# A change to a kernel

A Trainium2 kernel in Tile for eight cores. Each change is traced through the code before it is run; then its result is given, and at the end why.

## The inputs

From the reference program:

~~~python
D_MODEL = 1024
BATCH = 1
SEQ = 2048
DEPTH = 2
GRID_W = 64
CTX_LEN = 256
BRANCH_W = D_MODEL // 4
D_MIX = 4 * BRANCH_W
MLA_V_DIM = 64
MLA_HEADS = BRANCH_W // MLA_V_DIM
MLA_NOPE_DIM = 64
MLA_ROPE_DIM = 32
MLA_QK_DIM = MLA_NOPE_DIM + MLA_ROPE_DIM
MLA_Q_RANK = 192
MLA_KV_RANK = 128
GQA_HEAD_DIM = 64
GQA_HEADS = BRANCH_W // GQA_HEAD_DIM
GQA_KV_HEADS = GQA_HEADS // 2
CHUNK = 128
CM_GROUPS = 4
CM_GDIM = BRANCH_W // CM_GROUPS
FNET_GROUPS = 4
Q_BLOCK = 128
ROPE_THETA = 10000.0
EPS = 1e-6
IN_SPLITS = (
    MLA_Q_RANK, MLA_KV_RANK, MLA_ROPE_DIM, BRANCH_W,
    GQA_HEADS * GQA_HEAD_DIM, GQA_KV_HEADS * GQA_HEAD_DIM, GQA_KV_HEADS * GQA_HEAD_DIM, BRANCH_W,
    BRANCH_W, BRANCH_W, BRANCH_W,
    BRANCH_W, BRANCH_W,
)
IN_WIDTH = sum(IN_SPLITS)
SPLIT_IDX = tuple(sum(IN_SPLITS[: i + 1]) for i in range(len(IN_SPLITS) - 1))
kernel_name = "hybrid_parallel_groups_mla_gqa_gmlp_fnet_dit"
_drawn_inputs = setup_float32
def setup_float32(seed: int = 0) -> dict:
    key = jax.random.key(0)
    ks = jax.random.split(key, 24)
    f32 = jnp.float32
    def nrm(k, shape, scale):
        return jax.random.normal(k, shape, f32) * scale
    def gain(k, shape):
        return 1.0 + 0.02 * jax.random.normal(k, shape, f32)
    L, D = DEPTH, D_MODEL
    return {
        "x": nrm(ks[0], (BATCH, SEQ, D), 1.0),
        "c": nrm(ks[1], (BATCH, D), 1.0),
        "ctx": nrm(ks[2], (BATCH, CTX_LEN, D), 1.0),
        "c_ctx": nrm(ks[3], (D,), 1.0),
        "norm_g": gain(ks[4], (L, D)),
        "w_mod": nrm(ks[5], (L, D, 3 * D), 0.5 * D ** -0.5),
        "b_mod": nrm(ks[6], (L, 3 * D), 0.02),
        "w_in": nrm(ks[7], (L, D, IN_WIDTH), D ** -0.5),
        "mla_q_norm": gain(ks[8], (L, MLA_Q_RANK)),
        "mla_w_uq": nrm(ks[9], (L, MLA_Q_RANK, MLA_HEADS * MLA_QK_DIM), MLA_Q_RANK ** -0.5),
        "mla_kv_norm": gain(ks[10], (L, MLA_KV_RANK)),
        "mla_w_ukv": nrm(ks[11], (L, MLA_KV_RANK, MLA_HEADS * (MLA_NOPE_DIM + MLA_V_DIM)), MLA_KV_RANK ** -0.5),
        "mla_qn": gain(ks[12], (L, MLA_QK_DIM)),
        "mla_kn": gain(ks[13], (L, MLA_QK_DIM)),
        "gqa_qn": gain(ks[14], (L, GQA_HEAD_DIM)),
        "gqa_kn": gain(ks[15], (L, GQA_HEAD_DIM)),
        "cm_ln_g": gain(ks[16], (L, BRANCH_W)),
        "cm_ln_b": nrm(ks[17], (L, BRANCH_W), 0.02),
        "cm_w_s": nrm(ks[18], (L, CM_GROUPS, CHUNK, CHUNK), CHUNK ** -0.5),
        "cm_b_s": gain(ks[19], (L, CM_GROUPS, CHUNK)),
        "fnet_w": nrm(ks[20], (L, BRANCH_W, BRANCH_W), BRANCH_W ** -0.5),
        "w_out": nrm(ks[21], (L, D_MIX, D), D_MIX ** -0.5),
    }
def setup_float32(seed=0):
    import zlib
    import numpy as np
    out = dict(_drawn_inputs(seed))
    spreads = {}
    factors = {'ctx': 8.0,
     'c_ctx': 8.0,
     'norm_g': 7.781,
     'b_mod': 2.866,
     'mla_q_norm': 21.376,
     'mla_w_uq': 5.269,
     'mla_kv_norm': 24.051,
     'mla_qn': 8.0,
     'mla_kn': 8.0,
     'gqa_qn': 8.0,
     'gqa_kn': 8.0,
     'cm_ln_g': 8.0,
     'cm_ln_b': 8.0,
     'cm_b_s': 8.0}
    for name, (base, spread) in spreads.items():
        noise = np.random.default_rng([zlib.crc32(name.encode()), seed]).standard_normal(out[name].shape)
        drawn = base * np.exp(spread * noise) if base else spread * noise
        out[name] = __import__('jax').numpy.asarray(drawn.astype(out[name].dtype))
    for name, factor in factors.items():
        out[name] = (out[name] * factor).astype(out[name].dtype)
    return out
def setup_inputs():
    return {k: jnp.asarray(v).astype(jnp.bfloat16) for k, v in setup_float32(0).items()}
~~~

## The kernel

This version passes the check below. Parts that the changes do not touch are left out, as marked.

~~~python
import contextlib
import numpy as np
import ml_dtypes
import concourse.bass as bass
from concourse import mybir
from concourse.libnrt import PhysicalAddress
from concourse.replica_groups import get_dma_mask_from_physical, logical_to_physical_core_id
BF = mybir.dt.bfloat16
F32 = mybir.dt.float32
HF = mybir.dt.float16
ALU = mybir.AluOpType
ACTF = mybir.ActivationFunctionType
AX = mybir.AxisListType
EPS = 1e-6
AXES = ("core_a", "core_b", "hbm")
GRP = [list(range(8))]
NT = 288
VW = 646
# ... lines 19 to 34 left out
def _consts():
# ... lines 36 to 60 left out
    cc = np.kron(np.eye(2), np.cos(ang)) * (0.5 / 8)
# ... lines 62 to 65 left out
def _rope_tabs():
    def tab(d, pos):
# ... lines 68 to 75 left out
    for r in range(8):
        p = np.arange(256 * r, 256 * r + 256)
        row, col = p // 64, p % 64
# ... lines 79 to 95 left out
        for par in range(2):
# ... lines 97 to 105 left out
def kernel(tc, ins, outs):
    nc = tc.nc
    ins = {k: v[tuple(slice(None) for _ in v.shape)] for k, v in ins.items()}
# ... lines 109 to 114 left out
    df_d = nc.inline_tensor(df_np, name="dftx")
# ... lines 116 to 120 left out
    def D(t):
        return t[:] if not isinstance(t, bass.AP) else t
    with (
        tc.sbuf_pool(name="cst", bufs=1) as cst,
        tc.psum_pool(name="ps", bufs=1) as ps,
        contextlib.ExitStack() as es,
    ):
        st_es = contextlib.ExitStack()
# ... lines 129 to 138 stand in the diff
        xk = cst.tile([96, 6, NT], HF, name="xk")
        xv = cst.tile([128, 2, VW], BF, name="xv")
# ... lines 141 to 154 stand in the diff
        dma(out=vc0[8:16, :], in_=ins["c_ctx"].rearrange("(k p) -> k p", p=128))
        cb = cst.tile([128, ncb], BF, name="cbs")
        dma(out=cb[:], in_=cb_d[:])
        wmt = cst.tile([128, 2 * 8 * 384 + 768], BF, name="wm", tag="Vall")
        wm = wmt[:, 0:6144].rearrange("p (l k c) -> p l k c", l=2, k=8)
        dma(out=wm[:, 0], in_=ins["w_mod"][0].rearrange("(k p) c -> p k c", p=128))
        bm = wmt[0:2, 6144:6912].rearrange("p (l c) -> p l c", l=2)
        dma(out=bm, in_=ins["b_mod"].partition_broadcast(2))
        xin = st.tile([128, 2, 1024], BF, name="xin")
        dma(out=xin[:], in_=ins["x"][0].rearrange("(h p) d -> p h d", p=128))
        cin = st.tile([32, 1024], BF, name="cin")
        dma(out=cin[:], in_=ins["ctx"][0])
# ... lines 167 to 171 left out
        WG = {"w0": (0, 352), "w1": (608, 512), "w2": (2144, 256), "w3": (352, 256), "w4": (1120, 1024), "w5": (2400, 256)}
        def load_w(l, names, W):
            for nm in names:
                c0, n = WG[nm]
# ... lines 176 to 189 left out
        def load_fw(l, W):
            fw = cst.tile([128, 2, 256], BF, name=f"fw_{l}", tag="fw")
            dma(out=fw[:], in_=ins["fnet_w"][l].rearrange("(k p) c -> p k c", p=128))
            W["fw"] = fw
        def load_wo(l):
            wo = cst.tile([128, 8, 1024], BF, name=f"wo_{l}", tag="w4")
            dma(out=wo[:], in_=ins["w_out"][l].rearrange("(k p) c -> p k c", p=128))
            return wo
        W0, mix = {}, {}
        load_w(0, ["w0"], W0)
        def C(nm, n, p=128, p_lo=0):
            return cb[p_lo:p, off[nm] : off[nm] + n]
        ident = C("ident", 128)
# ... lines 203 to 209 stand in the diff
        ce = st.tile([128, 16], F32, name="ce")
        nc.scalar.activation(ce[:], vcc[:], ACTF.Exp, scale=-1.0)
        nc.vector.tensor_scalar_add(ce[:], ce[:], 1.0)
        nc.vector.reciprocal(ce[:], ce[:])
        cs = cst.tile([128, 2, 8], HF, name="cs")
        nc.vector.tensor_mul(cs[:].rearrange("p a k -> p (a k)"), ce[:], vcc[:])
        mods = cst.tile([2, 2, 384], F32, name="mods")
        modc = cst.tile([128, 2, 24, 2], F32, name="modc")
        Amod = cst.tile([128, 2, 2, 8], F32, name="Amod")
        vc_ = cst.tile([128, 64], F32, name="vcols")
        def mod_vec(l):
            mp = A()
# ... lines 222 to 230 left out
        def mod_send(l):
            dst = modall if l == 0 else Modd
            with tc.collective(replica_groups=GRP, shared_outs=[dst[:]], sems=1) as cc:
                (recv,) = cc.sems
                inc = cc.remote_dma_broadcast_einops(dst[:], mods[:, l, :], remote_sem=recv, repeat="R p f -> S p R f")
                cc.wait_inc(recv, inc, acquire=[dst[:]])
# ... lines 237 to 255 left out
        pdma(out=vr[32:34, 0:64], in_=ins["mla_kv_norm"][:, 64:128])
        pdma(out=vr[34:36, :], in_=ins["mla_q_norm"][:, 0:128])
        pdma(out=vr[36:38, 0:64], in_=ins["mla_q_norm"][:, 128:192])
        pdma(out=vr[38:40, 0:96], in_=ins["mla_qn"][:, :])
        pdma(out=vr[40:42, 0:96], in_=ins["mla_kn"][:, :])
        for o in (0, 64):
            pdma(out=vr[42:44, o : o + 64], in_=ins["gqa_qn"][:, :])
            pdma(out=vr[44:46, o : o + 64], in_=ins["gqa_kn"][:, :])
        load_w(0, ["w1"], W0)
        tabg = cst.tile([128, 2, NT], F32, name="tabgs")
        dma(out=tabg[:], in_=tg_d[bass.ds(pid, 1), :, :].rearrange("o p (a t) -> (o p) a t", a=2))
        tabm = cst.tile([96, 2, NT], F32, name="tabms")
# ... lines 268 to 274 stand in the diff
                    nc.tensor.transpose(out=tpx[:, kk, h * 128 : h * 128 + 128], in_=xin[:, h, k * 128 : k * 128 + 128], identity=ident)
                nc.tensor.transpose(out=tpx[:, kk, 256:288], in_=cin[:, k * 128 : k * 128 + 128], identity=C("ident", 32, 32))
            if k2 % 2:
# ... lines 278 to 284 stand in the diff
        dma(out=wm[:, 1], in_=ins["w_mod"][1].rearrange("(k p) c -> p k c", p=128))
        Kall = cst.tile([128, 8, 6, NT], HF, name="Kall", tag="Kall")
        Call = nc.dram_tensor("Call", [32, 8, VW + 256], BF, kind="Internal")
        load_w(0, ["w2", "w4"], W0)
        dma(out=Kall[96:128].rearrange("p r h t -> p (r h t)"), in_=ki_d[:])
        lng = cst.tile([128, 2, 256], BF, name="lng")
        dma(out=lng[:], in_=ins["cm_ln_g"].partition_broadcast(128))
        lnb = cst.tile([128, 2, 256], BF, name="lnb")
        dma(out=lnb[:], in_=ins["cm_ln_b"].partition_broadcast(128))
        p0 = (pid % 4) * 32
        cbs = cst.tile([1, 8, 128], BF, name="cbsr")
        dma(out=cbs[:], in_=ins["cm_b_s"].rearrange("l g p -> (l g p)").unsqueeze(0).rearrange("o (a p) -> o a p", p=128))
        cbc = cst.tile([1, 4, 32], BF, name="cbcr")
# ... lines 298 to 305 stand in the diff
        wk = es.enter_context(tc.sbuf_pool(name="wk", bufs=2, reuse_waits="tile"))
        cws = wk.tile([128, 8, 128], BF, name="cws", tag="t10", bufs=1)
        dma(out=cws[:], in_=ins["cm_w_s"].rearrange("l g p q -> p (l g) q"))
        cwc = wk.tile([32, 4, 128], BF, name="cwc", tag="att", bufs=1)
        dma(out=cwc[:], in_=ins["cm_w_s"][0, :, bass.ds(p0, 32), :].rearrange("g p q -> p g q"))
# ... lines 311 to 322 stand in the diff
            hot_np = np.zeros((8, 128, 2), np.float32)
            for r in range(8):
                hot_np[r, :, r // 4] = 1
            hot_d = nc.inline_tensor(hot_np, name="hot")
            hot = wk.tile([128, 2], F32, name="hots", bufs=1)
            dma(out=hot[:], in_=hot_d[bass.ds(pid, 1), :, :].rearrange("o p a -> (o p) a"))
            wsTn = cst.tile([128, 2, 4, 32], BF, name="wsTn")
            for n in range(2):
                nc.vector.tensor_scalar(wsTn[:, n, :, :], wsTc[:], hot[:, n : n + 1], None, op0=ALU.mult)
            return wsT, wsTn
        ET = mybir.EngineType
        norm = {}
        def sumsq(k):
            sq = wk.tile([128, NT], BF, name="sqx", tag="sqx", bufs=2)
            nc.scalar.activation(sq[:], xT[:, k, :], ACTF.Square)
# ... lines 338 to 344 stand in the diff
            sumsq_mm(k)
        def layer(l, W):
            last = l == 1
            NQ = 256 if last else NT
# ... lines 349 to 352 left out
            gq = cst.tile([128, 2], F32, name=f"gq{l}", tag="gq")
# ... lines 354 to 358 left out
            hx = wk.tile([128, 8, NT], HF, name="hx", tag="hx", bufs=1)
            def proj(dst, w, c0, M, n=NT):
                for k in range(8):
                    nc.tensor.matmul(dst, lhsT=w[:, k, c0 : c0 + M], rhs=hx[:, k, 0:n], start=k == 0, stop=k == 7)
            pA = A()
            pBC = MM()
            for k in range(8):
# ... lines 366 to 368 left out
                Ac, sc_ = Amod[:, l, 1, k : k + 1], modc[:, l, k, 1:2]
                nc.scalar.activation(hx[:, k, 0:256], tx[:, 0:256], ACTF.Identity, bias=sx, scale=Ax)
                nc.gpsimd.tensor_scalar(hx[:, k, 256:288], tx[:, 256:288], Ac, sc_, op0=ALU.mult, op1=ALU.add)
                for dst, w, c0, M in ((pBC[:, 0:NT], "w0", 128, 128), (pBC[0:96, 512 : 512 + NT], "w0", 256, 96), (pA[:, 0:NT], "w0", 0, 128)):
# ... lines 373 to 379 stand in the diff
                    nc.vector.scalar_tensor_tensor(out=tab[:, i, :, 0:n], in0=s, scalar=gain, in1=tabx[:, i, 0:n].unsqueeze(1).broadcast_to([P, m, n]), op0=ALU.mult, op1=ALU.mult)
                return g
            def hn_n(g):
                P, m, n = g["P"], g["m"], g["n"]
                g["rs"] = wk.tile([P, m, NT], F32, name="rs_", tag="rs_", bufs=2)
                for j in range(m):
                    p = A()
                    nc.tensor.matmul(p[:, 0:n], lhsT=C("ones", 128, P) if P == 96 else C("oblk", 128), rhs=g["sq"][:, j, 0:n], start=True, stop=True)
                    nc.scalar.activation(g["rs"][:, j, 0:n], p[0:P, 0:n], ACTF.Ln, bias=EPS, scale=1.0 / (96 if P == 96 else 64))
                nc.scalar.activation(g["rs"][:, :, 0:n], g["rs"][:, :, 0:n], ACTF.Exp, scale=-0.5)
            def hn_r(g, out):
                P, m, n, tab = g["P"], g["m"], g["n"], g["tab"]
                rot = MM()[0:P, :].rearrange("p (m t) -> p m t", m=2)
                for j in range(m):
                    nc.tensor.matmul(rot[:, j, 0:n], lhsT=C("ident", P, P), rhs=tab[:, 0, j, 0:n], start=True, stop=False)
# ... lines 395 to 428 left out
                    nc.tensor.matmul(p[0:tn, 256:384], lhsT=hx[:, k, t0 : t0 + tn], rhs=W["w1"][:, k, 384:512], start=k == 0, stop=k == 7)
# ... lines 430 to 439 left out
                    nc.tensor.matmul(p[0:tn, 0:256], lhsT=hx[:, k, t0 : t0 + tn], rhs=W["w4"][:, k, 512:768], start=k == 0, stop=k == 7)
# ... lines 441 to 455 left out
                    nc.tensor.matmul(p[64:96, j * 512 : j * 512 + NT], lhsT=cb[64:96, off["ident"] + 64 : off["ident"] + 96], rhs=kr[64:96, :], start=True, stop=True)
# ... lines 457 to 476 left out
            nc.scalar.activation(sqcq[:, 0, 0:NQ], cqs[:, 0, 0:NQ], ACTF.Square)
            nc.scalar.activation(sqcq[0:64, 1, 0:NQ], cqs[0:64, 1, 0:NQ], ACTF.Square)
            tok_v(2)
            if not last:
                tok_f(2)
                tok_vn(2)
            if not last:
# ... lines 484 to 498 stand in the diff
            vcx = wk.tile([128, 2, VW + 256], BF, name="vcx", tag="vcx", bufs=1)
            for i in range(4):
                nc.gpsimd.dma_start(out=vcx[32 * i : 32 * i + 32, :, :], in_=Call[:].rearrange("p (n i) c -> p n i c", i=4)[:, :, i, :])
            sscq = A()
            nc.tensor.matmul(sscq[:, 0:NQ], lhsT=ones, rhs=sqcq[:, 0, 0:NQ], start=True, stop=False)
            nc.tensor.matmul(sscq[:, 0:NQ], lhsT=C("ones", 128, 64), rhs=sqcq[0:64, 1, 0:NQ], start=False, stop=True)
            rcq = wk.tile([128, NT], F32, name="rcq", tag="rkv", bufs=1)
            nc.scalar.activation(rcq[:, 0:NQ], sscq[:, 0:NQ], ACTF.Ln, bias=EPS, scale=1.0 / 192)
            nc.scalar.activation(rcq[:, 0:NQ], rcq[:, 0:NQ], ACTF.Exp, scale=-0.5)
# ... lines 508 to 516 stand in the diff
                    h = h0 + j
                    nc.tensor.matmul(p[0:96, j * 512 : j * 512 + NQ], lhsT=W["uq"][:, 0, h * 96 : h * 96 + 96], rhs=cqn[:, 0, 0:NQ], start=True, stop=False)
                    nc.tensor.matmul(p[0:96, j * 512 : j * 512 + NQ], lhsT=W["uq"][0:64, 1, h * 96 : h * 96 + 96], rhs=cqn[0:64, 1, 0:NQ], start=False, stop=True)
                return hn_s(96, 2, NQ, gq[0:96, 0:1], tabm, p[0:96, :].rearrange("p (m t) -> p m t", m=2)[:, :, 0:NQ])
            def q2_s():
                p = MM()
                for j in range(2):
                    proj(p[:, j * 512 : j * 512 + NQ], W["w1"], 128 * j, 128, NQ)
                return hn_s(128, 2, NQ, gq[:, 1:2], tabg, p[:].rearrange("p (m t) -> p m t", m=2)[:, :, 0:NQ])
            def out_q1(h0):
                return lambda t1, rr: nc.vector.tensor_mul(qm[0:96, h0 : h0 + 2, 0:NQ], t1, rr)
# ... lines 528 to 539 left out
                nc.tensor.matmul(p[:, 0:256], lhsT=C("cc", 128), rhs=W["fw"][:, i, :], start=True, stop=True)
# ... lines 541 to 550 left out
            gq2 = q2_s()
            hn_r(gqb, out_q1(2))
            hn_n(gq2)
            u_step(1)
# ... lines 555 to 566 stand in the diff
            def cm(j):
                wsT = mix["w"][0]
                p = A()
                for half in range(2):
                    for gg in range(2):
                        g = 2 * j + gg
                        o = p[64 * gg : 64 * gg + 64, half * 128 : half * 128 + 128]
                        nc.tensor.matmul(o, lhsT=vn[:, half, g * 64 : g * 64 + 64], rhs=wsT[:, l * 4 + g, :], start=True, stop=False)
                        nc.tensor.matmul(o, lhsT=C("ones", 64, 1), rhs=cbs[:, l * 4 + g, :], start=False, stop=True)
                us = wk.tile([128, NT], BF, name="us", tag="us")
                nc.vector.scalar_tensor_tensor(out=us[:, 0:256], in0=p[:, 0:256], scalar=0.5, in1=uT[:, j, 0:256], op0=ALU.mult, op1=ALU.mult)
                nc.vector.tensor_mul(yT[:, 4 + j, 0:256], us[:, 0:256], G[:, 4 + j, 0:256])
            def mixw():
                mix["w"] = token_mix()
            def vx(kt):
                R, half = kt // 2, kt % 2
                return Vall[:, R, half * VW : half * VW + VW]
            def kvh(h):
                return h if h < 4 else 4 + (h - 4) // 2
            def k_pass2(h, kt):
                if kt < 16:
                    R, half = kt // 2, kt % 2
                    return Kall[:, R, kvh(h), half * 128 : half * 128 + 128]
                n = kt - 16
                return Kc[:, kvh(h), n * 128 : n * 128 + 128]
            def qa(h):
                return (qm[:, h, :], 96) if h < 4 else (qg[:, h - 4, :], 64)
            def vh(h, kt):
                o = kvh(h) * 65
# ... lines 596 to 649 stand in the diff
            FE = wk.tile([128, 4, 2, 256], BF, name="FE", tag="hx", bufs=1)
            AB = wk.tile([128, 2, 2, 256], BF, name="AB", tag="t10", bufs=1)
# ... lines 652 to 669 stand in the diff
                for ct in range(2):
                    for m in range(2):
                        nc.tensor.matmul(p[:, 0:256], lhsT=M12[:, ct, m, j * 128 : j * 128 + 128], rhs=AB[:, ct, m, :], start=i == 0, stop=i == 3)
                        i += 1
                nc.vector.tensor_mul(yT[:, 6 + j, 0:256], p[:, 0:256], G[:, 6 + j, 0:256])
            cx = {}
            def ctx_s1(hb):
                p = A()
                for i in range(4):
                    h = 4 * hb + i
                    q, P = qa(h)
                    nc.tensor.matmul(p[32 * i : 32 * i + 32, 0:256], lhsT=q[:, 256:288], rhs=Kc[:, kvh(h), :], start=True, stop=True)
                cx[hb] = wk.tile([128, 1], HF, name="nmc", tag="nm")
                nc.vector.tensor_reduce(cx[hb][:], p[:, 0:256], axis=AX.X, op=ALU.max, negate=True)
            def ctx_row(hb):
                rowp = A()
                P = 96 if hb == 0 else 64
                nc.tensor.matmul(rowp[P : P + 1, 0:128], lhsT=cx[hb][:], rhs=ident, start=True, stop=True)
                dst = (qm if hb == 0 else qg)[P : P + 1, :, 256:288]
                nc.vector.tensor_copy(dst, rowp[P : P + 1, 0:128].rearrange("p (h t) -> p h t", h=4))
            def ctx_s2():
                p = A()
                for h in range(8):
                    q, P = qa(h)
# ... lines 694 to 696 left out
                cx["pt"] = wk.tile([128, 16, 32], BF, name="ptc", tag="ptc", bufs=1)
                nc.scalar.activation(cx["pt"][:], p[:].rearrange("p (a b) -> p a b", b=32), ACTF.Exp)
                cx["att"] = wk.tile([32, 512], BF, name="attc", tag="attc", bufs=1)
            def ctx_pv(hb):
                pvc = A()
                pvv = pvc[0:32, 0:260].rearrange("p (h c) -> p h c", c=65)
                for i in range(4):
                    h = 4 * hb + i
                    for n in range(2):
                        nc.tensor.matmul(pvv[:, i, :], lhsT=cx["pt"][:, h * 2 + n, :], rhs=vh(h, 16 + n), start=n == 0, stop=n == 1)
                rec = wk.tile([32, 4, 1], F32, name="recc", tag="recc")
# ... lines 708 to 714 stand in the diff
            def ctx_cm(j):
                p = A()
                for gg in range(2):
                    g = 2 * j + gg
                    o = p[64 * gg : 64 * gg + 64, 0:32]
                    for n in range(2):
                        nc.tensor.matmul(o, lhsT=vcx[:, n, VW + g * 64 : VW + 64 + g * 64], rhs=mix["w"][1][:, n, g, :], start=n == 0, stop=False)
                    nc.tensor.matmul(o, lhsT=C("ones", 64, 1), rhs=cbc[:, g, :], start=False, stop=True)
                us = wk.tile([128, NT], BF, name="us", tag="us")
                nc.vector.scalar_tensor_tensor(out=us[:, 0:32], in0=p[:, 0:32], scalar=0.5, in1=uT[:, j, 256:288], op0=ALU.mult, op1=ALU.mult)
                nc.vector.tensor_mul(yT[:, 4 + j, 256:288], us[:, 0:32], G[:, 4 + j, 256:288])
            def ctx_f1():
                cx["AB"] = wk.tile([128, 2, 64], BF, name="ABc", tag="ABc", bufs=1)
                p = A()
                for ct in range(2):
                    for kt in range(2):
                        nc.tensor.matmul(p[:, ct * 64 : ct * 64 + 64], lhsT=vcx[:, kt, 390 + ct * 128 : 518 + ct * 128], rhs=dfc[:, kt, :], start=kt == 0, stop=kt == 1)
                nc.vector.tensor_copy(cx["AB"][:].rearrange("p a b -> p (a b)"), p[:, 0:128])
            def ctx_f2():
                p = A()
                for j in range(2):
                    i = 0
                    for ct in range(2):
                        for m in range(2):
# ... lines 739 to 800 stand in the diff
                if not last:
                    nc.vector.scalar_tensor_tensor(out=xT[:, d, 256:288], in0=p[:, 256:288], scalar=modc[:, l, 16 + d, 1:2], in1=xT[:, d, 256:288], op0=ALU.mult, op1=ALU.add)
                    sumsq(d)
                    if d:
                        sumsq_mm(d - 1)
                        if d == 7:
                            sumsq_mm(7)
                elif d % 2 == 0 and d:
# ... lines 809 to 825 stand in the diff
        oB = cst.tile([128, 8, 512], BF, name="oB", tag="Vall")
        land = [oA[:, 0], oA[:, 1], oA[:, 2], oB[:]]
        with tc.collective(replica_groups=GRP, shared_outs=[oA[:], oB[:]], sems=4) as cc:
            for arm in tc.SwitchCoreId([ET.Pool, ET.SP]):
# ... lines 830 to 832 left out
                for i in range(4):
                    cc.remote_dma(land[i][:, me, :], xtm[i][:].rearrange("p h c -> p (h c)"), remote_sem=cc.sems[i], pid=root.pnc, routing_id=root.rid, dma_engine_mask=mask)
                if me == 0:
# ... lines 836 to 838 left out
                    for i in range(4):
                        cc.wait_inc(cc.sems[i], n, acquire=[land[i]])
                    for i in range(4):
                        dma(out=ov[:, :, :, i * 256 : i * 256 + 256], in_=land[i].rearrange("p r (h c) -> p r h c", h=2))
~~~

## The check

Each version is built for the chip and then run in the instruction-level simulator with its race detector on. The run must end, and the outputs must be finite and agree with the reference within bounds. A version can fail by a data race, a semaphore race, a deadlock, NaN or inf, wrong values, a read of memory that it has not written, or a refusal by the build. The simulator fills memory that was never written with NaN and refuses most reads of bytes that still belong to an earlier tile. Tile gives a tile its slot at its first write; tiles of one tag take their slots in the order in which the code first writes them, while other ready work may be reordered; a deadlock over slots is found when the kernel is built.

## Change 1, to the kernel above

~~~diff
--- before.py
+++ after.py
@@ -129,10 +129,17 @@
         st = st_es.enter_context(tc.sbuf_pool(name="st", bufs=1))
         pid = nc.sync.partition_id()
         dma = nc.sync.dma_start
-        def A(name="a"):
-            return ps.tile([128, 512], F32, name="psa", tag="a", bufs=3)
+        ring = {"a": 0, "m": 0, "na": 3}
+        def A(shape=(128, 512), dt=F32):
+            i = ring["a"] % ring["na"]
+            ring["a"] += 1
+            return ps.tile(list(shape), dt, name="psa", offset=2048 * i)
         def MM():
-            return ps.tile([128, 1024], F32, name="psm", tag="mm", bufs=2)
+            i = ring["m"] % 2
+            ring["m"] += 1
+            return ps.tile([128, 1024], F32, name="psm", offset=2048 * (3 + 2 * i))
+        def PV(shape=(128, 512)):
+            return ps.tile(list(shape), F32, name="pspv", offset=2048 * 7)
         def after(ins_, prev, sync=True):
             cl = mybir.DependencyClass.Sync if sync else mybir.DependencyClass.NoSync
             tc.add_manual_dep(ins_.ins, prev.ins.name, mybir.DependencyInfo(cl, mybir.DependencyReason.DATA), reason="order")
@@ -141,14 +148,12 @@
         xc = cst.tile([32, VW + 256], BF, name="xc")
         qm = cst.tile([128, 4, NT], HF, name="qm")
         qg = cst.tile([128, 4, NT], HF, name="qg")
-        nmz = cst.tile([128, 2, 2, 128], HF, name="nmz")
         nc.vector.memset(xk[64:96, 4:6, :], 0.0)
         nc.vector.memset(xk[64:65, 4:6, :], 1.0)
         nc.vector.memset(xv[:, :, 0:390].rearrange("p a (h c) -> p a h c", c=65)[:, :, :, 64:65], 2.0)
         nc.vector.memset(xc[:, 0:390].rearrange("p (h c) -> p h c", c=65)[:, :, 64:65], 2.0)
         nc.vector.memset(qm[96:128, :, :], 0.0)
         nc.vector.memset(qg[64:128, :, :], 0.0)
-        nc.vector.memset(nmz[:], 0.0)
         pdma = nc.gpsimd.dma_start
         vc0 = st.tile([16, 128], BF, name="vc0")
         dma(out=vc0[0:8, :], in_=ins["c"].rearrange("o (k p) -> (o k) p", p=128))
@@ -203,7 +208,7 @@
         ones = C("ones", 128)
         nc.scalar.preload_act_table_set("natural_log_exp_and_others")
         Modd = nc.dram_tensor("Modd", [2, 8, 384], F32, kind="Internal")
-        cps = ps.tile([128, 1024], BF, name="psb", tag="a", bufs=3)
+        cps = A((128, 1024), BF)
         nc.tensor.transpose(out=cps[:, 0:16], in_=vc0[:, :], identity=C("ident", 16, 16))
         vcc = st.tile([128, 16], F32, name="vcc")
         nc.vector.tensor_copy(vcc[:], cps[:, 0:16])
@@ -268,7 +273,7 @@
         dma(out=tabm[:], in_=tm_d[bass.ds(pid, 1), :, :].rearrange("o p (a t) -> (o p) a t", a=2))
         xT = cst.tile([128, 8, NT], F32, name="xT")
         for k2 in range(4):
-            tpx = ps.tile([128, 2, 512], BF, name="psb2", tag="a", bufs=3)
+            tpx = A((128, 2, 512), BF)
             for kk in range(2):
                 k = 2 * k2 + kk
                 for h in range(2):
@@ -278,7 +283,7 @@
                 nc.scalar.copy(xT[:, 2 * k2 : 2 * k2 + 2, :], tpx[:, :, 0:NT])
             else:
                 nc.vector.tensor_copy(xT[:, 2 * k2 : 2 * k2 + 2, :], tpx[:, :, 0:NT])
-        cps = ps.tile([128, 1024], BF, name="psb", tag="a", bufs=3)
+        cps = A((128, 1024), BF)
         nc.tensor.transpose(out=cps[:, 0:64], in_=vr[:, :], identity=C("ident", 64, 64))
         nc.vector.tensor_copy(vc_[:], cps[:, 0:64])
         mod_cols0()
@@ -298,8 +303,6 @@
         dma(out=cbc[:], in_=ins["cm_b_s"][0:1, :, bass.ds(p0, 32)])
         load_w(0, ["w3", "w5"], W0)
         load_fw(0, W0)
-        dfx = cst.tile([128, 8, 2, 256], BF, name="dfxs")
-        dma(out=dfx[:], in_=df_d[bass.ds(pid, 1), :, :].rearrange("o p (a b t) -> (o p) a b t", a=8, b=2))
         dfc = cst.tile([128, 2, 64], BF, name="dfcs")
         dma(out=dfc[:], in_=dfc_d[bass.ds(pid, 1), :, :].rearrange("o p (a t) -> (o p) a t", a=2))
         st_es.close()
@@ -311,12 +314,12 @@
         def token_mix():
             wsT = cst.tile([128, 8, 128], BF, name="wsT")
             for g2 in range(2):
-                tpw = ps.tile([128, 4, 128], BF, name="psb3", tag="a", bufs=3)
+                tpw = A((128, 4, 128), BF)
                 for g in range(4):
                     nc.tensor.transpose(out=tpw[:, g, :], in_=cws[:, g2 * 4 + g, :], identity=ident)
                 nc.vector.tensor_copy(wsT[:, g2 * 4 : g2 * 4 + 4, :], tpw[:])
             wsTc = wk.tile([128, 4, 32], BF, name="wsTc", bufs=1)
-            tpw = ps.tile([128, 4, 32], BF, name="psb4", tag="a", bufs=3)
+            tpw = A((128, 4, 32), BF)
             for g in range(4):
                 nc.tensor.transpose(out=tpw[:, g, :], in_=cwc[:, g, :], identity=C("ident", 32, 32))
             nc.vector.tensor_copy(wsTc[:], tpw[:])
@@ -338,7 +341,7 @@
             norm["sq", k] = sq
         def sumsq_mm(k):
             if k == 0:
-                norm["ss"] = ps.tile([128, 512], F32, name="pss", tag="pv", bufs=1)
+                norm["ss"] = PV()
             nc.tensor.matmul(norm["ss"][:, 0:NT], lhsT=ones, rhs=norm.pop(("sq", k))[:], start=k == 0, stop=k == 7)
         for k in range(8):
             sumsq(k)
@@ -373,7 +376,7 @@
                     nc.tensor.matmul(dst, lhsT=W[w][:, k, c0 : c0 + M], rhs=hx[:, k, :], start=k == 0, stop=k == 7)
             def hn_s(P, m, n, gain, tabx, s):
                 g = dict(P=P, m=m, n=n)
-                g["tab"] = tab = wk.tile([P, 2, m, NT], HF, name="tab", tag="pt", bufs=4)
+                g["tab"] = tab = wk.tile([P, 2, m, NT], HF, name="tab", tag="pt", bufs=3)
                 g["sq"] = wk.tile([P, m, NT], BF, name="sqh", tag="sq", bufs=2)
                 nc.scalar.activation(g["sq"][:, :, 0:n], s, ACTF.Square)
                 for i in range(2):
@@ -484,15 +487,16 @@
                 mix["V"] = cst.tile([128, 8, 2 * VW], BF, name="Vall", tag="Vall")
             Vall = mix["V"]
             sh_outs = [Kall[0:96].rearrange("p r h t -> p r (h t)"), Vall[:], Call[:]]
-            with tc.collective(replica_groups=GRP, shared_outs=[Kall[:], Vall[:], Call[:]], sems=3) as cc:
+            with tc.collective(replica_groups=GRP, shared_outs=[Kall[:], Vall[:], Call[:]] + ([] if last else [Modd[:]]), sems=3 if last else 4) as cc:
                 incs = []
                 for src, dst, sem in (
                     (xk[:].rearrange("p h t -> p (h t)"), sh_outs[0], cc.sems[0]),
                     (xv[:].rearrange("p h t -> p (h t)"), sh_outs[1], cc.sems[1]),
                     (xc[:], sh_outs[2], cc.sems[2]),
+                    *(() if last else ((mods[:, 1, :], Modd[:], cc.sems[3]),)),
                 ):
                     incs.append(cc.remote_dma_broadcast_einops(dst, src, remote_sem=sem, repeat="R p f -> S p R f"))
-                for sem, inc, acq in zip(cc.sems, incs, (Kall, Vall, Call)):
+                for sem, inc, acq in zip(cc.sems, incs, (Kall, Vall, Call) if last else (Kall, Vall, Call, Modd)):
                     cc.wait_inc(sem, inc, acquire=[acq[:]])
             Kc = wk.tile([128, 6, 256], HF, name="Kc", tag="Kc", bufs=1)
             nc.gpsimd.tensor_copy(Kc[:].rearrange("p h (r t) -> p h r t", r=8), Kall[:, :, :, 256:288].rearrange("p r h t -> p h r t"))
@@ -508,9 +512,6 @@
             cqn = wk.tile([128, 2, NT], HF, name="cqn", tag="cqn", bufs=1)
             nc.vector.scalar_tensor_tensor(out=cqn[:, 0, 0:NQ], in0=cqs[:, 0, 0:NQ], scalar=gcol(34 + l), in1=rcq[:, 0:NQ], op0=ALU.mult, op1=ALU.mult)
             nc.vector.scalar_tensor_tensor(out=cqn[0:64, 1, 0:NQ], in0=cqs[0:64, 1, 0:NQ], scalar=gcol(36 + l, 64), in1=rcq[0:64, 0:NQ], op0=ALU.mult, op1=ALU.mult)
-            if last:
-                nc.gpsimd.memset(qm[96:97, :, :], 0.0)
-                nc.gpsimd.memset(qg[64:65, :, :], 0.0)
             def q1_s(h0):
                 p = MM()
                 for j in range(2):
@@ -555,12 +556,22 @@
             hn_r(gq2, out_q2)
             for i in range(2):
                 m12_step(i)
+            dfx = cst.tile([128, 8, 2, 256], BF, name="dfxs", tag="w1")
+            dma(out=dfx[:], in_=df_d[bass.ds(pid, 1), :, :].rearrange("o p (a b t) -> (o p) a b t", a=8, b=2))
+            ring["na"] = 7
             G = wk.tile([128, 8, NT], BF, name="G", tag="G", bufs=1)
             yT = wk.tile([128, 8, NT], BF, name="yT", tag="yT", bufs=1)
-            def gate(i):
+            gp = {}
+            def gate(i, part):
                 wn, c0 = (("w3", 0), ("w4", 0), ("w4", 768), ("w5", 0))[i // 2]
-                p = MM()
-                proj(p[:, 0:NQ], W[wn], c0 + 128 * (i % 2), 128, NQ)
+                c0 += 128 * (i % 2)
+                if part == 0:
+                    gp[i] = A()
+                p = gp[i]
+                for k in range(4 * part, 4 * part + 4):
+                    nc.tensor.matmul(p[:, 0:NQ], lhsT=W[wn][:, k, c0 : c0 + 128], rhs=hx[:, k, 0:NQ], start=k == 0, stop=k == 7)
+                if part == 0:
+                    return
                 th = wk.tile([128, NT], BF, name="th", tag="us")
                 nc.scalar.activation(th[:, 0:NQ], p[:, 0:NQ], ACTF.Tanh, scale=0.5)
                 nc.vector.scalar_tensor_tensor(out=G[:, i, 0:NQ], in0=th[:, 0:NQ], scalar=1.0, in1=p[:, 0:NQ], op0=ALU.add, op1=ALU.mult)
@@ -596,54 +607,47 @@
                 if kt < 16:
                     return vx(kt)[:, o : o + 65]
                 return vcx[:, kt - 16, o : o + 65]
-            mxs, pts = {}, {}
-            pvt = ps.tile([128, 3, 2, 65], F32, name="psv", tag="pv", bufs=1)
+            mxs, nms, Ss, Ps, pts = {}, {}, {}, {}, {}
+            pvt = PV((128, 7, 65))
             att = wk.tile([128, 2, 512], BF, name="att", tag="att", bufs=1)
-            def p1(h, c):
+            def smax(r, c):
+                h, half = r // 2, r % 2
                 q, _ = qa(h)
                 if c == 0:
-                    mxs[h] = wk.tile([128, 2, 5], F32, name="mx", tag="mx")
-                mx = mxs[h]
-                if c < 4:
-                    for half in range(2):
-                        p = A()
-                        nc.tensor.matmul(p[:], lhsT=q[:, half * 128 : half * 128 + 128], rhs=Kall[:, 2 * c : 2 * c + 2, kvh(h), 0:256], start=True, stop=True)
-                        nc.vector.tensor_reduce(mx[:, half, c : c + 1], p[:], axis=AX.X, op=ALU.max)
-                else:
-                    p = A()
-                    for half in range(2):
-                        nc.tensor.matmul(p[:, half * 256 : half * 256 + 256], lhsT=q[:, half * 128 : half * 128 + 128], rhs=Kc[:, kvh(h), :], start=True, stop=True)
-                    nc.vector.tensor_reduce(mx[:, :, 4], p[:].rearrange("p (a b) -> p a b", a=2), axis=AX.X, op=ALU.max)
-                    P = 96 if h < 4 else 64
-                    nc.vector.tensor_reduce(nmz[:, h // 4, :, P], mx[:], axis=AX.X, op=ALU.max, negate=True)
-            def row(h):
-                q, P = qa(h)
-                rowp = A()
-                for half in range(2):
-                    nc.tensor.matmul(rowp[:, half * 128 : half * 128 + 128], lhsT=nmz[:, h // 4, half, :], rhs=ident, start=True, stop=True)
-                nc.scalar.copy(q[P : P + 1, 0:256], rowp[P : P + 1, 0:256])
-            def p2(h, c):
-                q, _ = qa(h)
-                m = 4 if c < 4 else 2
-                pt = wk.tile([128, 4, 256], BF, name="pt", tag="pt", bufs=4)
-                pts[h, c] = pt
-                p = MM()
-                for j in range(m):
-                    nc.tensor.matmul(p[:, j * 256 : j * 256 + 256], lhsT=k_pass2(h, 4 * c + j), rhs=q[:, 0:256], start=True, stop=True)
-                nc.scalar.activation(pt[:, 0:m, :], p[:, 0 : 256 * m].rearrange("p (a b) -> p a b", b=256), ACTF.Exp)
-            def pv(h, c):
-                pt = pts.pop((h, c))
-                o = pvt[:, h % 3, :, :]
-                for half in range(2):
-                    for j in range(4 if c < 4 else 2):
-                        kt = 4 * c + j
-                        nc.tensor.matmul(o[:, half, :], lhsT=pt[:, j, half * 128 : half * 128 + 128], rhs=vh(h, kt), start=kt == 0 and half == 0, stop=kt == 17 and half == 1)
+                    mxs[r] = wk.tile([128, 5], F32, name="mx", tag="mx", bufs=2)
+                n = 512 if c < 4 else 256
+                p = Ss[r, c] = A()
+                rhs = Kall[:, 2 * c : 2 * c + 2, kvh(h), 0:256] if c < 4 else Kc[:, kvh(h), :]
+                nc.tensor.matmul(p[:, 0:n], lhsT=q[:, half * 128 : half * 128 + 128], rhs=rhs, start=True, stop=True)
+                nc.vector.tensor_reduce(mxs[r][:, c : c + 1], p[:, 0:n], axis=AX.X, op=ALU.max)
                 if c == 4:
-                    rec = wk.tile([128, 2, 1], F32, name="rec", tag="rec")
-                    nc.vector.reciprocal(rec[:], o[:, :, 64:65])
-                    nc.vector.tensor_mul(att[:, :, h * 64 : h * 64 + 64], o[:, :, 0:64], rec[:].broadcast_to([128, 2, 64]))
+                    nms[r] = wk.tile([128, 1], F32, name="nmr", tag="nmr", bufs=3)
+                    nc.vector.tensor_reduce(nms[r][:], mxs.pop(r)[:], axis=AX.X, op=ALU.max, negate=True)
+            def ex(r, c):
+                n = 512 if c < 4 else 256
+                if c == 0:
+                    Ps[r] = wk.tile([128, 2304], BF, name="P", tag="pt", bufs=3)
+                nc.scalar.activation(Ps[r][:, 512 * c : 512 * c + n], Ss.pop((r, c))[:, 0:n], ACTF.Exp, bias=nms[r][:])
+                if c == 4:
+                    if r % 3 == 2:
+                        pt = cst.tile([128, 18, 128], BF, name="PT", tag="w0")
+                    else:
+                        pt = wk.tile([128, 18, 128], BF, name="PT", tag="rs_", bufs=2)
+                    pts[r] = pt
+                    nc.sync.dma_start_transpose(out=pt[:], in_=Ps.pop(r)[:])
+            def pv(r, c):
+                h, half = r // 2, r % 2
+                pt = pts[r]
+                o = pvt[:, r % 7, :]
+                for kt in range(4 * c, min(4 * c + 4, 18)):
+                    nc.tensor.matmul(o, lhsT=pt[:, kt, :], rhs=vh(h, kt), start=kt == 0, stop=kt == 17)
+                if c == 4:
+                    pts.pop(r)
+                    rec = wk.tile([128, 1], F32, name="rec", tag="rec")
+                    nc.vector.reciprocal(rec[:], o[:, 64:65])
+                    nc.vector.tensor_scalar(att[:, half, h * 64 : h * 64 + 64], o[:, 0:64], rec[:], None, op0=ALU.mult)
             def fin(i):
-                tpo = ps.tile([128, 256], BF, name="psf", tag="a", bufs=3)
+                tpo = A((128, 256), BF)
                 for half in range(2):
                     nc.tensor.transpose(out=tpo[:, half * 128 : half * 128 + 128], in_=att[:, half, i * 128 : i * 128 + 128], identity=ident)
                 nc.vector.tensor_mul(yT[:, i, 0:256], tpo[:], G[:, i, 0:256])
@@ -652,18 +656,18 @@
             fv = Vall[:].rearrange("p r (h c) -> p r h c", h=2)[:, :, :, 390:646]
             dft = {}
             def fold():
-                nc.vector.tensor_add(FE[:], fv[:, 0:4], fv[:, 4:8])
-                nc.vector.tensor_sub(fv[:, 4:8], fv[:, 0:4], fv[:, 4:8])
+                nc.gpsimd.tensor_add(FE[:], fv[:, 0:4], fv[:, 4:8])
+                nc.gpsimd.tensor_sub(fv[:, 4:8], fv[:, 0:4], fv[:, 4:8])
             def dft_step(i):
                 if i == 0:
-                    dft["p"] = MM()
+                    dft[0], dft[1] = A(), A()
                 ct, par, q = i // 4, (i // 2) % 2, i % 2
                 for kt in range(4 * q, 4 * q + 4):
                     src = FE[:, kt // 2, kt % 2, :] if par == 0 else fv[:, 4 + kt // 2, kt % 2, :]
-                    nc.tensor.matmul(dft["p"][:, ct * 512 + par * 256 : ct * 512 + par * 256 + 256], lhsT=src[:, ct * 128 : ct * 128 + 128], rhs=dfx[:, kt, par, :], start=kt == 0, stop=kt == 7)
+                    nc.tensor.matmul(dft[ct][:, par * 256 : par * 256 + 256], lhsT=src[:, ct * 128 : ct * 128 + 128], rhs=dfx[:, kt, par, :], start=kt == 0, stop=kt == 7)
             def dft_out():
                 for ct in range(2):
-                    nc.scalar.copy(AB[:, ct].rearrange("p m (s two) -> p two m s", two=2), dft["p"][:, ct * 512 : ct * 512 + 512].rearrange("p (two m s) -> p two m s", two=2, m=2))
+                    nc.scalar.copy(AB[:, ct].rearrange("p m (s two) -> p two m s", two=2), dft[ct][:].rearrange("p (two m s) -> p two m s", two=2, m=2))
             def dft_fin(j):
                 p = A()
                 i = 0
@@ -708,7 +712,7 @@
                 nc.vector.reciprocal(rec[:], pvv[:, :, 64:65])
                 nc.vector.tensor_mul(cx["att"][:, hb * 256 : hb * 256 + 256].rearrange("p (h c) -> p h c", c=64), pvv[:, :, 0:64], rec[:].broadcast_to([32, 4, 64]))
             def ctx_tr():
-                tpc = ps.tile([128, 4, 32], BF, name="psc", tag="a", bufs=3)
+                tpc = A((128, 4, 32), BF)
                 for i in range(4):
                     nc.tensor.transpose(out=tpc[:, i, :], in_=cx["att"][:, i * 128 : i * 128 + 128], identity=C("ident", 32, 32))
                 nc.vector.tensor_mul(yT[:, 0:4, 256:288], tpc[:], G[:, 0:4, 256:288])
@@ -739,62 +743,77 @@
                             nc.tensor.matmul(p[:, j * 32 : j * 32 + 32], lhsT=M12[:, ct, m, j * 128 : j * 128 + 128], rhs=cx["AB"][:, ct, m * 32 : m * 32 + 32], start=i == 0, stop=i == 3)
                             i += 1
                 nc.vector.tensor_mul(yT[:, 6:8, 256:288], p[:, 0:64].rearrange("p (a b) -> p a b", a=2), G[:, 6:8, 256:288])
-            extra = {i: [lambda i=i: gate(i)] for i in range(7)}
-            extra[7] = [lambda: gate(7)]
-            extra[10] = [lambda: cm(0)]
-            extra[13] = [lambda: cm(1)]
+            wo = cst.tile([128, 8, 1024], BF, name=f"wo_{l}", tag="w4")
+            wp = {}
+            def wo_load(k):
+                dma(out=wo[:, k, :], in_=ins["w_out"][l, 128 * k : 128 * k + 128, :])
+            def wo_mm(d, ks):
+                if d not in wp:
+                    wp[d] = A()
+                for k in ks:
+                    nc.tensor.matmul(wp[d][:, 0:NQ], lhsT=wo[:, k, d * 128 : d * 128 + 128], rhs=yT[:, k, 0:NQ], start=k == 4, stop=k == 3)
+            KS = (4, 5, 6, 7, 0, 1, 2)
+            extra = {}
+            def at(s, *fns):
+                extra.setdefault(s, []).extend(fns)
+            for n, i in enumerate((2, 3, 4, 5, 0, 1, 6, 7)):
+                at(4 * n, lambda i=i: gate(i, 0))
+                at(4 * n + 2, lambda i=i: gate(i, 1))
+            at(19, mixw) if not last else None
+            at(33, lambda: cm(0))
+            at(35, lambda: cm(1), fold)
+            for k in range(8):
+                at(5 * (k + 5) + 4, lambda k=k: wo_load(k))
+            if not last:
+                at(36, lambda: ctx_s1(0))
+                at(41, lambda: ctx_s1(1), lambda: ctx_row(0))
+                at(44, lambda: ctx_row(1))
+                at(47, ctx_s2)
+                at(51, lambda: ctx_pv(0))
+                at(54, lambda: ctx_pv(1))
+                at(57, ctx_tr)
+                at(60, lambda: ctx_cm(0))
+                at(63, lambda: ctx_cm(1))
+                at(66, ctx_f1)
+                at(69, ctx_f2)
             for i in range(8):
-                extra[41 + i] = [lambda i=i: dft_step(i)]
-            extra[40] = [fold]
-            extra[49] = [dft_out]
-            extra[50] = [lambda: dft_fin(0), lambda: dft_fin(1)]
-            if not last:
-                extra[9] = [mixw]
-                extra[12] = [lambda: ctx_s1(0)]
-                extra[14] = [lambda: ctx_s1(1), lambda: ctx_row(0)]
-                extra[16] = [lambda: ctx_row(1)]
-                extra[18] = [ctx_s2]
-                extra[21] = [lambda: ctx_pv(0)]
-                extra[23] = [lambda: ctx_pv(1)]
-                extra[26] = [ctx_tr]
-                extra[28] = [lambda: ctx_cm(0)]
-                extra[31] = [lambda: ctx_cm(1)]
-                extra[33] = [ctx_f1]
-                extra[36] = [ctx_f2]
-            if True:
-                for s in range(51):
-                    if s < 40:
-                        p1(s // 5, s % 5)
-                    if s >= 5 and s % 5 == 0 and s <= 40:
-                        row(s // 5 - 1)
-                    if 0 <= s - 7 < 40:
-                        p2((s - 7) // 5, (s - 7) % 5)
-                    if 0 <= s - 9 < 40:
-                        pv((s - 9) // 5, (s - 9) % 5)
-                    for fn in extra.get(s, ()):
-                        fn()
-                    t = s - 10 - 9
-                    if t >= 0 and t % 10 == 1:
-                        fin(t // 10)
-                fin(3)
+                at(80 + i // 2, lambda i=i: dft_step(i))
+            at(84, dft_out)
+            at(89, lambda: dft_fin(0), lambda: dft_fin(1))
+            for i in range(3):
+                at(92 + i, lambda i=i: wo_mm(i, KS))
+            LAG = 4
+            for s in range(80 + 5 * LAG):
+                r, c = s // 5, s % 5
+                if r < 16:
+                    smax(r, c)
+                if 1 <= r < 17:
+                    ex(r - 1, c)
+                if r >= LAG:
+                    pv(r - LAG, c)
+                for fn in extra.get(s, ()):
+                    fn()
+                if c == 2 and r > LAG and (r - LAG) % 4 == 0:
+                    fin((r - LAG) // 4 - 1)
+            for d in range(3, 5):
+                wo_mm(d, KS)
+            fin(3)
             if not last:
                 nc.scalar.preload_act_table_set("natural_log_exp_and_others")
-            wo = load_wo(l)
             xo, xtm = None, []
             if last:
                 xo = wk.tile([128, 8, 256], BF, name="xo", tag="hx", bufs=1)
             def to_tokens(i):
                 t = wk.tile([128, 2, 256], BF, name="xtm", tag="xtm", bufs=4)
-                tpo = ps.tile([128, 2, 256], BF, name="pso", tag="mm", bufs=2)
+                tpo = A((128, 2, 256), BF)
                 for h in range(2):
                     for d in range(2):
                         nc.tensor.transpose(out=tpo[:, h, d * 128 : d * 128 + 128], in_=xo[:, 2 * i + d, h * 128 : h * 128 + 128], identity=ident)
                 nc.scalar.copy(t[:], tpo[:])
                 xtm.append(t)
             for d in range(8):
-                p = A()
-                for k in range(8):
-                    nc.tensor.matmul(p[:, 0:NQ], lhsT=wo[:, k, d * 128 : d * 128 + 128], rhs=yT[:, k, 0:NQ], start=k == 0, stop=k == 7)
+                wo_mm(d, (3,) if d < 5 else KS + (3,))
+                p = wp.pop(d)
                 gtx = modc[:, l, 16 + d, 0:1]
                 dst = xo[:, d, :] if last else xT[:, d, 0:256]
                 nc.vector.scalar_tensor_tensor(out=dst, in0=p[:, 0:256], scalar=gtx, in1=xT[:, d, 0:256], op0=ALU.mult, op1=ALU.add)
@@ -809,17 +828,17 @@
                     to_tokens(d // 2 - 1)
                 elif d == 7:
                     to_tokens(3)
+            ring["na"] = 3
             return xtm
-        with tc.manual_schedule(engines={ET.PE, ET.DVE, ET.Activation}):
+        with tc.manual_schedule(engines={ET.PE, ET.DVE, ET.Activation, ET.SP}):
             layer(0, W0)
-        mod_send(1)
         mod_cols1(wk)
         W1 = {}
         load_w(1, ["w0"], W1)
         load_lat(1, W1)
         load_w(1, ["w1", "w2", "w3", "w4", "w5"], W1)
         load_fw(1, W1)
-        with tc.manual_schedule(engines={ET.PE, ET.DVE, ET.Activation}):
+        with tc.manual_schedule(engines={ET.PE, ET.DVE, ET.Activation, ET.SP}):
             xtm = layer(1, W1)
         ov = outs[0][0].rearrange("(r h p) d -> p r h d", r=8, h=2)
         oA = cst.tile([128, 3, 8, 512], BF, name="oA", tag="Kall")
~~~

### Trace

**Step 1. Hunks in order.**
- `A`, `MM`, `PV`: tagged PSUM rings become tiles at fixed `offset`. `A` uses banks 0 to `na`-1, `MM` uses 3-4 and 5-6, `PV` uses 7.
- `nmz` and its memset go.
- `cps`, `tpx`, `tpw` come from `A`.
- `dfx` moves into the layer under tag `w1`. `norm["ss"]` becomes `PV()`. `hn_s` `tab` drops to 3 buffers.
- The layer 0 collective also carries `mods[:, 1, :]` to `Modd`, with 4 semaphores. The later `mod_send(1)` goes.
- The memsets of `qm[96:97]` and `qg[64:65]` go.
- `ring["na"] = 7`. `gate` splits in two parts holding one `A` tile.
- Attention becomes `smax`, `ex`, a DMA transpose, `pv`. `P` is on tag `pt`; `PT` is on `rs_` and `w0`.
- `fold` goes to GpSimd; `dft` uses two `A` tiles.
- `wo` loads per k into tag `w4`; `wo_mm` holds `wp[d]`; there is a new step table.
- PE, DVE, Activation and now SP are under `manual_schedule`.

**Step 2. Space.** `P` is 2304*2 = 4608 B, three buffers, 13824 against 4*2304 = 9216: +4608. `PT` is 18*128*2 = 4608 B and raises `rs_` from 2304 to 4608, two buffers: +4608. `nmz` (1024) and the separate `dfx` (8192) are gone: -9216. The rest is tens of bytes. Growth is small and the total cannot be formed. `PT` fits `w0` (8*352*2 = 5632 B), and `dfx` fits `w1` (8192 B).

**Step 3. Does the softmax still get its maximum?** The row in `q[P]` is replaced by `bias=nms[r][:]`, a [128,1] operand with query on partitions, matching `p[:, 0:n]`. Rows 96 and 64 keep zeros in columns 0:256 from the initial memsets; `ctx_row` writes only 256:288, which layer 1 does not use. Values hold.

**Step 4. Transposed probabilities.** `P` columns are 512c+n, in the order `Kall[:, 2c:2c+2]`, so key tile kt = 4c+j agrees with `vx`. `pt[:, kt, :]` is key by query and serves as `lhsT` for K = key. The operand is 2-byte, SBUF, on HWDGE, which the Trainium skill's DMA page asks of a plain transpose. One queue carries all of them.

**Step 5. `pvt`.** 7*65*4 = 1820 B fits one bank. `start=kt == 0` clears bits for the whole bank, but group r ends at c = 4 before r+1 starts, so no open sum is lost. The PSUM page says the bits, not the data, are cleared, so the earlier result stays readable.

**Step 6. `wo` and `w4`.** Gates 2 to 5 read `w4` at steps 0 to 14; `wo_load(0)` is at step 29. `wo_mm` starts at k = 4 and stops at k = 3. At 92, `yT` 0 to 2 exist (`fin` at 42, 62, 82), 4 and 5 from 33 and 35, 6 and 7 from 89. All are written before use.

**Step 7. Does the seven-bank ring ever wrap onto a tile whose reader comes too late?** Within a step the order is `smax`, `ex`, `pv`, extras. `Ss` from step s is released by `ex` at step s+5. Allocations in layer 0 from `na = 7`, numbered relatively, where #n takes the bank of #n-7:
- s0: smax #0, gate #1. s1 #2, s2 #3, s3 #4. s4: smax #5, gate #6. s5: smax #7 takes #0, released by `ex` of step 5. That `ex` needs only `nms[0]` from step 4, so it can run.
- s6 #8, s7 #9, s8 #10 and gate #11, s9 #12, s10 #13, s11 #14, s12 #15 and gate #16, s13 #17. #17 takes #10 (smax of s8), released in step 13 itself. The same harmless case.
- s14 #18, s15 #19, s16 #20 and gate #21, s17 #22, s18 #23.

One extra every four steps therefore fits.

**Step 8. The trip with `mixw`.** `at(19, mixw) if not last` calls `token_mix`, which takes three `A` tiles (two in the `g2` loop, one for `wsTc`).
- s19: smax #24; mixw #25 takes #18 (s14, `ex` at 19); #26 takes #19 (s15, `ex` at 20); #27 takes #20 (s16, `ex` at 21).
- s20: smax #28 takes #21 (gate of s16, finished at 18); gate for n = 5 is #29 and takes #22 (s17, `ex` at 22).
- s21: smax #30 takes #23, the `Ss` of s18, released by `ex` at step 23.

#26, #27 and #29 wait on later ACT instructions, yet `ex` at 20, 21 and 22 need only `Ss` and `nms[3]`, all from steps up to 19. ACT can run ahead that far.

**Step 9. Can ACT reach `ex` of step 23 while PE stands at smax of step 21?** The n = 5 gate is registered by `at(4 * n + 2, lambda i=i: gate(i, 1))`, at step 22. Its `nc.scalar.activation(th[:, 0:NQ], p[:, 0:NQ], ACTF.Tanh, scale=0.5)` sits in ACT order after `ex` of 22 and before `ex` of 23. It reads `gp[i]`, completed by the part 1 matmuls at step 22. Those follow smax of step 21 in PE order.

So smax(21) on PE waits for ACT `ex` of 23 to free the bank. That `ex` stands behind the tanh of 22 on ACT, and the tanh waits for PE matmuls behind smax(21). `manual_schedule(engines={ET.PE, ET.DVE, ET.Activation, ET.SP})` covers both engines, so neither order can be changed. The ring is closed.

**Step 10. Is the wait on the old `Ss` real?** `Ss.pop((r, c))[:, 0:n]` in `ex` is an access of that tile, and a tile's release depends on all its accessors. The reduction on DVE is done early but does not release it. Both tiles use offset 2048*i for the same i, since 30-23 = 7. Starting the ring at another i shifts every index alike.

**Step 11. Remaining places.** Layer 1 skips `mixw`, so its gates alone wrap as in step 7. `PT` at r = 3 waits for `pv(0, 4)` at step 24 on SP only, and PE does not depend on it before `pv(3)`. `wp[0..4]` plus `fin(3)` take six banks, and the seventh serves `to_tokens(0)`. The reduction of `tab` from four buffers to three depends on left-out lines. The computation of `mods[:, 1, :]` before the collective is also left out.

**Step 12. Weighing.** The values look right, and no unordered access appeared. The cycle of step 9 does not depend on timing: PE and ACT orders are fixed and the bank index is a constant of the code. It is met in layer 0 at step 21, and should be found when slots are assigned at build. The forecast is a deadlock over the PSUM ring.

Verdict before the run: it deadlocks (chance of passing: 7 in 100).

### Result

The version deadlocked.

~~~text
concourse.bass_interp.DeadlockException: Deadlock detected!
Tile w3_1_1959 (needed by I-1960, InstDMACopy from kernel.py::182) is waiting for a slot of tag 'w3' of pool 'cst' (bufs=1); all of that tag's slots are held by w3_0_267.
Tile w5_1_1963 (needed by I-1964, InstDMACopy from kernel.py::182) is waiting for a slot of tag 'w5' of pool 'cst' (bufs=1); all of that tag's slots are held by w5_0_269.
Tile w1_1_1955 (needed by I-1956, InstDMACopy from kernel.py::182) is waiting for a slot of tag 'w1' of pool 'cst' (bufs=1); all of that tag's slots are held by dfxs_738.
Tile FE_744 (needed by I-1141, InstTensorTensor from kernel.py::659) is waiting for a slot of tag 'hx' of pool 'wk' (bufs=1); all of that tag's slots are held by hx_316.
Tile psa_943 (needed by I-944, InstMatmult from kernel.py::621) is waiting for a slot of tag 'offset=6144 bytes=2048 bufs=1 align_bytes=32' of pool 'ps' (bufs=1); all of that tag's slots are held by psa_884.
If the tiles on a line above must be live at the same time, raise bufs= for their tag or give some of them another tag.
If tiles on the same bytes must be live at the same time, give one of them other bytes, for example with offset= or a larger ring window.
Core 0, ins I-945, InstTensorReduce from kernel.py::622 deadlocked waiting for instruction I-944, InstMatmult from kernel.py::621 to complete in instruction I-945
Core 0, ins I-947, InstMatmult from kernel.py::643 deadlocked waiting for instruction I-944, InstMatmult from kernel.py::621 to start in instruction I-947
Core 0, ins I-948, InstMatmult from kernel.py::643 deadlocked waiting for instruction I-947, InstMatmult from kernel.py::643 to start in instruction I-948
Core 0, ins I-949, InstMatmult from kernel.py::643 deadlocked waiting for instruction I-948, InstMatmult from kernel.py::643 to start in instruction I-949
Core 0, ins I-952, InstMatmult from kernel.py::621 deadlocked waiting for instruction I-950, InstMatmult from kernel.py::643 to start in instruction I-952
[cut]
~~~

## Trying a fix

Steps 8 to 10 found it: `psa_943` (I-944) is the `smax` of step 21, `psa_884` the `Ss` of step 18, the bank is offset 6144. Scores need five private banks, since extras shift one shared ring; moving `mixw` alone would leave steps 44 and 64 closed.

~~~diff
--- before.py
+++ after.py
@@ -130,7 +130,7 @@
         pid = nc.sync.partition_id()
         dma = nc.sync.dma_start
-        ring = {"a": 0, "m": 0, "na": 3}
+        ring = {"a": 0, "m": 0, "na": 3, "lo": 0}
         def A(shape=(128, 512), dt=F32):
-            i = ring["a"] % ring["na"]
+            i = ring["lo"] + ring["a"] % ring["na"]
             ring["a"] += 1
             return ps.tile(list(shape), dt, name="psa", offset=2048 * i)
@@ -559,5 +559,5 @@
             dfx = cst.tile([128, 8, 2, 256], BF, name="dfxs", tag="w1")
             dma(out=dfx[:], in_=df_d[bass.ds(pid, 1), :, :].rearrange("o p (a b t) -> (o p) a b t", a=8, b=2))
-            ring["na"] = 7
+            ring.update(lo=5, na=2)
             G = wk.tile([128, 8, NT], BF, name="G", tag="G", bufs=1)
             yT = wk.tile([128, 8, NT], BF, name="yT", tag="yT", bufs=1)
@@ -617,5 +617,5 @@
                     mxs[r] = wk.tile([128, 5], F32, name="mx", tag="mx", bufs=2)
                 n = 512 if c < 4 else 256
-                p = Ss[r, c] = A()
+                p = Ss[r, c] = ps.tile([128, 512], F32, name="psa", offset=2048 * c)
                 rhs = Kall[:, 2 * c : 2 * c + 2, kvh(h), 0:256] if c < 4 else Kc[:, kvh(h), :]
                 nc.tensor.matmul(p[:, 0:n], lhsT=q[:, half * 128 : half * 128 + 128], rhs=rhs, start=True, stop=True)
@@ -786,8 +786,10 @@
             for s in range(80 + 5 * LAG):
                 r, c = s // 5, s % 5
+                if s == 80:
+                    ring.update(a=5, lo=0, na=7)
+                if 1 <= r < 17:
+                    ex(r - 1, c)
                 if r < 16:
                     smax(r, c)
-                if 1 <= r < 17:
-                    ex(r - 1, c)
                 if r >= LAG:
                     pv(r - LAG, c)
~~~

Scores use bank c, freed by an `ex` now written before the next `smax`; extras alternate over banks 5 and 6, never more than one long-lived gate. That also covers steps 44 and 64, where `ex` needed the new row's maximum. From step 80 all seven banks serve: two `dft`, one `fin`, two `dft_fin`, five `wp`, then `fin(3)`, each finding a finished tile. No space is added. The transpose, `tab` buffers and four-semaphore collective remain untested risks. Chance of passing: 69 in 100.

The patched version passed the check.

The patched version passed, so the split ring, the reordered `ex` and the step-80 reset work together in the simulator; none was run alone or on a chip. It cures the fault. The change's shared seven-bank ring now starts only at step 80; before it, extras get two banks and scores cannot use a sixth. "Scores need five private banks" is too strong: a bank must stay reserved only until its Exp. No run tested the closure at steps 44 and 64.

## Why change 1 failed

By the code and the slot rules, a bank may be retaken while its last reader is still ahead only if nothing that this reader, or an instruction ahead of it on its queue, awaits comes after the new tile's first write, by data or by a fixed queue order. At step 44 the blocked reader itself, `ex(8, 0)`, needs `nms[8]` from the new `smax`; step 64 repeats this. Before the change, each `A` score was reduced at once and recomputed in `MM` for its Exp, so none was held for five steps.

On a chip. The build stops while the instructions are being ordered, so no program exists and nothing reaches a chip.

The trace in hindsight. The forecast was right, and by the real cause: the steps that decide it, 7 to 10, hold. Step 9 rested on `manual_schedule` fixing PE and ACT order; the printed chain of "to start" waits agrees for PE, and no line on ACT is printed.

Step 11 did not follow the `ctx` extras of layer 0, where the same ring closes again by count. It also left the smaller `tab` ring and the earlier write of `mods[:, 1, :]` to left-out lines. The patched version changes neither and passed, so both are sound as far as the simulator shows; the failing build itself ran no values.

To carry over. When PSUM tiles move to a hand-made ring of fixed offsets under a fixed engine order, number the allocations through every crowded step, not only the first, and check that each bank's last reader is issued before the bank is taken again. If it is not, follow that reader's own inputs and what stands ahead of it on its queue.
